# Out-projection and half-0 MLP phases: new step offsets for the normalisation and residual generators, skip rows for token block 1 prefetched into `y` slots, one more cached weight remainder

A Trainium2 kernel in Tile, reviewed for correctness before it was run.

## The reference

~~~python
import jax, jax.numpy as jnp
from jax import lax
import numpy as np
D_MODEL = 1024
BATCH = 1
SEQ = 2048
DEPTH = 1
PLE_DIM = 256
MIX_WIDTH = D_MODEL
GDN_WIDTH = MIX_WIDTH // 2
HGRN_WIDTH = MIX_WIDTH - GDN_WIDTH
HEAD_DIM = 128
GDN_HEADS = GDN_WIDTH // HEAD_DIM
HGRN_HEADS = HGRN_WIDTH // HEAD_DIM
CONV_WIDTH = 4
GDN_CHUNK = 64
HGRN_CHUNK = 16
D_FF = 4 * D_MODEL
EPS = 1e-6
OFF_GDN_QKV = 0
OFF_GDN_Z = OFF_GDN_QKV + 3 * GDN_WIDTH
OFF_GDN_A = OFF_GDN_Z + GDN_WIDTH
OFF_GDN_B = OFF_GDN_A + GDN_HEADS
OFF_HG_F = OFF_GDN_B + GDN_HEADS
OFF_HG_I = OFF_HG_F + HGRN_WIDTH
OFF_HG_Q = OFF_HG_I + HGRN_WIDTH
OFF_HG_G = OFF_HG_Q + HGRN_WIDTH
IN_COLS = OFF_HG_G + HGRN_WIDTH
kernel_name = 'hymba_gdn_hgrn2_sandwich_ple'
def rms_norm(x, w):
    xf = x.astype(jnp.float32)
    xf = xf * lax.rsqrt(jnp.mean(xf * xf, axis=-1, keepdims=True) + EPS)
    return (xf * w.astype(jnp.float32)).astype(x.dtype)
def gated_head_norm(o, w, z):
    o = o * lax.rsqrt(jnp.mean(o * o, axis=-1, keepdims=True) + EPS)
    return o * w.astype(jnp.float32) * jax.nn.silu(z)
def l2norm(t):
    return t * lax.rsqrt(jnp.sum(t * t, axis=-1, keepdims=True) + EPS)
def causal_depthwise_conv(x, w):
    k_w = w.shape[0]
    xp = jnp.pad(x, ((0, 0), (k_w - 1, 0), (0, 0)))
    return lax.conv_general_dilated(xp, w[:, None, :], window_strides=(1,), padding='VALID',
                                    dimension_numbers=('NWC', 'WIO', 'NWC'),
                                    feature_group_count=x.shape[-1])
def gated_delta_rule_chunked(q, k, v, g, beta):
    bsz, t_len, nh, dk = q.shape
    dv = v.shape[-1]
    c = GDN_CHUNK
    n = t_len // c
    q = q * (dk ** -0.5)
    q, k, v = (t.transpose(0, 2, 1, 3).reshape(bsz, nh, n, c, t.shape[-1]) for t in (q, k, v))
    g, beta = (t.transpose(0, 2, 1).reshape(bsz, nh, n, c) for t in (g, beta))
    gc = jnp.cumsum(g, axis=-1)
    causal = jnp.tril(jnp.ones((c, c), bool))
    strict = jnp.tril(jnp.ones((c, c), bool), -1)
    decay = jnp.exp(jnp.where(causal, gc[..., :, None] - gc[..., None, :], -jnp.inf))
    k_beta = k * beta[..., None]
    v_beta = v * beta[..., None]
    lmat = jnp.einsum('bhncd,bhnsd->bhncs', k_beta, k) * decay
    a_mat = jnp.eye(c, dtype=jnp.float32) + jnp.where(strict, lmat, 0.0)
    solve = lambda rhs: lax.linalg.triangular_solve(a_mat, rhs, left_side=True, lower=True,
                                                    unit_diagonal=True)
    u = solve(v_beta)
    w = solve(k_beta * jnp.exp(gc)[..., None])
    qk = jnp.einsum('bhncd,bhnsd->bhncs', q, k) * decay
    qg = q * jnp.exp(gc)[..., None]
    k_tail = k * jnp.exp(gc[..., -1:] - gc)[..., None]
    chunk_decay = jnp.exp(gc[..., -1])
    xs = tuple(jnp.moveaxis(t, 2, 0) for t in (u, w, qk, qg, k_tail, chunk_decay))
    def step(s, inp):
        u_n, w_n, qk_n, qg_n, kt_n, cd_n = inp
        v_new = u_n - jnp.einsum('bhcd,bhde->bhce', w_n, s)
        o = jnp.einsum('bhcd,bhde->bhce', qg_n, s) + jnp.einsum('bhcs,bhse->bhce', qk_n, v_new)
        s = s * cd_n[..., None, None] + jnp.einsum('bhcd,bhce->bhde', kt_n, v_new)
        return s, o
    s0 = jnp.zeros((bsz, nh, dk, dv), jnp.float32)
    _, o = lax.scan(step, s0, xs)
    return o.transpose(1, 0, 3, 2, 4).reshape(bsz, t_len, nh, dv)
def hgrn2_chunked(q, k, v, log_f):
    bsz, t_len, nh, dk = q.shape
    dv = v.shape[-1]
    c = HGRN_CHUNK
    n = t_len // c
    to_chunks = lambda t: jnp.moveaxis(t.reshape(bsz, n, c, nh, t.shape[-1]), 1, 0)
    bc = jnp.cumsum(to_chunks(log_f), axis=2)
    causal = jnp.tril(jnp.ones((c, c), bool))[None, :, :, None, None]
    def step(s, inp):
        q_n, k_n, v_n, b_n = inp
        pair = jnp.exp(jnp.where(causal, b_n[:, :, None] - b_n[:, None, :], -jnp.inf))
        att = jnp.einsum('bihd,bjhd,bijhd->bhij', q_n, k_n, pair)
        o = jnp.einsum('bhij,bjhe->bihe', att, v_n) + jnp.einsum('bihd,bhde->bihe', q_n * jnp.exp(b_n), s)
        b_last = b_n[:, -1]
        s = s * jnp.exp(b_last)[..., None] + jnp.einsum('bjhd,bjhe->bhde',
                                                         k_n * jnp.exp(b_last[:, None] - b_n), v_n)
        return s, o
    s0 = jnp.zeros((bsz, nh, dk, dv), jnp.float32)
    _, o = lax.scan(step, s0, (to_chunks(q), to_chunks(k), to_chunks(v), bc))
    return jnp.moveaxis(o, 0, 1).reshape(bsz, t_len, nh, dv)
def setup_inputs(seed: int = 0) -> dict:
    key = jax.random.key(seed)
    ks = jax.random.split(key, 20)
    f32 = jnp.float32
    nrm = lambda k, shape, scale: scale * jax.random.normal(k, shape, f32)
    gain = lambda k, shape: 1.0 + 0.02 * jax.random.normal(k, shape, f32)
    return {
        'x': jax.random.normal(ks[0], (BATCH, SEQ, D_MODEL), f32),
        'p': jax.random.normal(ks[1], (DEPTH, BATCH, SEQ, PLE_DIM), f32),
        'pre_mix_norm': gain(ks[2], (DEPTH, D_MODEL)),
        'w_in': nrm(ks[3], (DEPTH, D_MODEL, IN_COLS), D_MODEL ** -0.5),
        'gdn_conv': nrm(ks[4], (DEPTH, CONV_WIDTH, 3 * GDN_WIDTH), CONV_WIDTH ** -0.5),
        'gdn_a_log': jnp.log(jax.random.uniform(ks[5], (DEPTH, GDN_HEADS), f32, 1.0, 16.0)),
        'gdn_dt_bias': nrm(ks[6], (DEPTH, GDN_HEADS), 0.1),
        'gdn_norm': gain(ks[7], (DEPTH, HEAD_DIM)),
        'hgrn_lb_logits': nrm(ks[8], (DEPTH, HGRN_WIDTH), 1.0),
        'hgrn_norm': gain(ks[9], (DEPTH, HEAD_DIM)),
        'w_out': nrm(ks[10], (DEPTH, MIX_WIDTH, D_MODEL), MIX_WIDTH ** -0.5),
        'post_mix_norm': gain(ks[11], (DEPTH, D_MODEL)),
        'pre_mlp_norm': gain(ks[12], (DEPTH, D_MODEL)),
        'w_mlp_up': nrm(ks[13], (DEPTH, D_MODEL, D_FF), D_MODEL ** -0.5),
        'w_mlp_down': nrm(ks[14], (DEPTH, D_FF, D_MODEL), D_FF ** -0.5),
        'post_mlp_norm': gain(ks[15], (DEPTH, D_MODEL)),
        'w_ple_proj': nrm(ks[16], (DEPTH, PLE_DIM, D_MODEL), PLE_DIM ** -0.5),
        'ple_norm': gain(ks[17], (DEPTH, D_MODEL)),
        'w_ple_gate': nrm(ks[18], (DEPTH, D_MODEL, D_MODEL), D_MODEL ** -0.5),
    }
def reference(x, p, pre_mix_norm, w_in, gdn_conv, gdn_a_log, gdn_dt_bias, gdn_norm,
              hgrn_lb_logits, hgrn_norm, w_out, post_mix_norm, pre_mlp_norm, w_mlp_up,
              w_mlp_down, post_mlp_norm, w_ple_proj, ple_norm, w_ple_gate):
    f32 = jnp.float32
    bsz, t_len, _ = x.shape
    lb_cum = jnp.cumsum(jax.nn.softmax(hgrn_lb_logits.astype(f32), axis=0), axis=0)
    lower_bounds = lb_cum - lb_cum[0:1]
    h = x
    for i in range(DEPTH):
        hn = rms_norm(h, pre_mix_norm[i])
        proj = jnp.einsum('btd,dc->btc', hn, w_in[i]).astype(f32)
        qkv = proj[..., OFF_GDN_QKV:OFF_GDN_Z]
        z_gdn = proj[..., OFF_GDN_Z:OFF_GDN_A].reshape(bsz, t_len, GDN_HEADS, HEAD_DIM)
        a_gdn = proj[..., OFF_GDN_A:OFF_GDN_B]
        b_gdn = proj[..., OFF_GDN_B:OFF_HG_F]
        f_pre = proj[..., OFF_HG_F:OFF_HG_I].reshape(bsz, t_len, HGRN_HEADS, HEAD_DIM)
        i_hg = proj[..., OFF_HG_I:OFF_HG_Q].reshape(bsz, t_len, HGRN_HEADS, HEAD_DIM)
        q_hg = proj[..., OFF_HG_Q:OFF_HG_G].reshape(bsz, t_len, HGRN_HEADS, HEAD_DIM)
        g_hg = proj[..., OFF_HG_G:IN_COLS].reshape(bsz, t_len, HGRN_HEADS, HEAD_DIM)
        qkv = jax.nn.silu(causal_depthwise_conv(qkv, gdn_conv[i].astype(f32)))
        q_a, k_a, v_a = jnp.split(qkv, 3, axis=-1)
        q_a = l2norm(q_a.reshape(bsz, t_len, GDN_HEADS, HEAD_DIM))
        k_a = l2norm(k_a.reshape(bsz, t_len, GDN_HEADS, HEAD_DIM))
        v_a = v_a.reshape(bsz, t_len, GDN_HEADS, HEAD_DIM)
        beta = jax.nn.sigmoid(b_gdn)
        g_dec = -jnp.exp(gdn_a_log[i].astype(f32)) * jax.nn.softplus(a_gdn + gdn_dt_bias[i].astype(f32))
        o_a = gated_delta_rule_chunked(q_a, k_a, v_a, g_dec, beta)
        o_a = gated_head_norm(o_a, gdn_norm[i], z_gdn)
        lb = lower_bounds[i].reshape(HGRN_HEADS, HEAD_DIM)
        log_f = jnp.logaddexp(jax.nn.log_sigmoid(f_pre), jnp.log(lb) + jax.nn.log_sigmoid(-f_pre))
        k_b = (1.0 - lb) * jax.nn.sigmoid(-f_pre)
        o_b = hgrn2_chunked(jax.nn.silu(q_hg), k_b, i_hg, log_f)
        o_b = gated_head_norm(o_b, hgrn_norm[i], g_hg)
        mix = jnp.concatenate([o_a.reshape(bsz, t_len, GDN_WIDTH),
                               o_b.reshape(bsz, t_len, HGRN_WIDTH)], axis=-1).astype(h.dtype)
        mix_out = jnp.einsum('btc,cd->btd', mix, w_out[i])
        h = h + rms_norm(mix_out, post_mix_norm[i])
        u = jnp.einsum('btd,df->btf', rms_norm(h, pre_mlp_norm[i]), w_mlp_up[i])
        y = jnp.einsum('btf,fd->btd', jnp.square(jax.nn.relu(u)), w_mlp_down[i])
        h = h + rms_norm(y, post_mlp_norm[i])
        e = rms_norm(jnp.einsum('bte,ed->btd', p[i], w_ple_proj[i]), ple_norm[i])
        gate = jax.nn.sigmoid(jnp.einsum('btd,de->bte', h, w_ple_gate[i]))
        h = h + e * gate
    return h
_drawn_inputs = setup_inputs
def setup_inputs(seed=0):
    import zlib
    import numpy as np
    out = dict(_drawn_inputs(seed))
    spreads = {}
    factors = {'gdn_a_log': 4.188,
     'gdn_dt_bias': 8.0,
     'gdn_norm': 21.2,
     'hgrn_norm': 15.867,
     'post_mix_norm': 10.544,
     'pre_mlp_norm': 14.339,
     'post_mlp_norm': 18.501,
     'ple_norm': 36.394}
    for name, (base, spread) in spreads.items():
        noise = np.random.default_rng([zlib.crc32(name.encode()), seed]).standard_normal(out[name].shape)
        drawn = base * np.exp(spread * noise) if base else spread * noise
        out[name] = __import__('jax').numpy.asarray(drawn.astype(out[name].dtype))
    for name, factor in factors.items():
        out[name] = (out[name] * factor).astype(out[name].dtype)
    return out
~~~

## The kernel before

This version passed the check below.

Parts that the change does not touch are left out, as marked.

~~~python
from contextlib import ExitStack
from functools import partial
import numpy as np
import concourse.bass as bass
import concourse.tile as tile
from concourse import mybir
from concourse._compat import with_exitstack
F32 = mybir.dt.float32
F32R = mybir.dt.float32r
BF16 = mybir.dt.bfloat16
U32 = mybir.dt.uint32
AF = mybir.ActivationFunctionType
ALU = mybir.AluOpType
AX = mybir.AxisListType
PSUM = bass.MemoryType.PSUM
DRAM = bass.MemoryType.DRAM
P = 128
T = 2048
D = 1024
KD = D // P
QT = 512
NQ = T // QT
NC = QT // P
FF = 4096
PLE = 256
EPS = 1e-6
LEVELS = (1, 2, 4, 8, 16, 32, 64)
SB = 32
NB = P // SB
GR = P // (NC * NB)
GC = SB // GR
R_PREMIX, R_POSTMIX, R_PREMLP, R_POSTMLP, R_PLE = 0, 8, 16, 24, 32
R_GNORM, R_HNORM, R_LB, R_CONV = 40, 41, 42, 46
N_ROWS = R_CONV + 48
C_IDENT, C_NEG, C_UNIT, C_MASK = 0, 1, 3, 4
N_CONST = C_MASK + len(LEVELS)
OUT_STEPS = (1, 5) + tuple(range(7, 15)) + (15, 25)
MLP_STEPS = (1, 5) + tuple(range(7, 25, 2))
A_STEPS = ((3, 6, 7, 8, 9, 10, 12, 14) + tuple(range(16, 24)) + (24, 26, 28, 30, 32, 34, 36)
           + tuple(o for c in range(38, 50, 3) for o in (c, c + 1.5, c + 2))
           + (50, 52, 54, 56, 57, 58, 60, 61))
I_STEPS = (22,)
B_STEPS = (24, 26, 28, 30, 32, 34, 36, 38, 40, 42, 43, 44, 45, 46, 48, 50, 52, 53, 54, 56, 57)
A_AHEAD = (-8, -6)
A_LAST = (A_STEPS[:16] + (24, 25, 27, 28, 29, 30, 31) + tuple(range(32, 44))
          + (44, 46, 48, 49, 50, 51, 53, 54))
B_LAST = tuple(range(24, 38)) + (39, 41, 42, 43, 44, 46, 47)
LAST = 44
# ... lines 49 to 64 left out
def trunk(ctx, tc, x, xT, pT, vecs, w_in, w_ab, gdn_a_log, gdn_dt_bias, w_out, w_up, w_down,
          w_ple, w_gate, consts, out):
    nc = tc.nc
    V, S, G, PE = nc.vector, nc.scalar, nc.gpsimd, nc.tensor
    c0 = ctx.enter_context(tc.tile_pool(name="c0", bufs=1))
    ra = ctx.enter_context(tc.tile_pool(name="ra", bufs=10))
    wctx = ctx.enter_context(ExitStack())
    wp = wctx.enter_context(tc.tile_pool(name="wp", bufs=3, side="right"))
    st = ctx.enter_context(tc.tile_pool(name="st", bufs=2))
    cp = ctx.enter_context(tc.tile_pool(name="cp", bufs=1))
    ones = cp.tile([P, P], F32R, name="ones")
    sm = ctx.enter_context(tc.tile_pool(name="sm", bufs=3))
    sm.tile([P, 16], F32, tag="pad", name="pad", bufs=1)
    dr = ctx.enter_context(tc.tile_pool(name="dr", bufs=1, space=DRAM))
    pm = ctx.enter_context(tc.tile_pool(name="pm", bufs=2, space=PSUM))
    pp = ctx.enter_context(tc.tile_pool(name="pp", bufs=4, space=PSUM))
    ph = pp
    po = ctx.enter_context(tc.tile_pool(name="po", bufs=2, space=PSUM))
    def bank(name, pool=None):
        return (pool or pm).tile([P, QT], F32, tag="ps", name=name)
    def blk(c):
        return slice(c * P, (c + 1) * P)
    mixers = ctx.enter_context(ExitStack())
    cm = mixers.enter_context(tc.tile_pool(name="cm", bufs=1))
    cst = cm.tile([P, N_CONST, P], F32, name="cst")
    rows = cp.tile([N_ROWS, P], F32, name="rows")
    dec = c0.tile([4, 2], F32, name="dec")
# ... lines 92 to 95 left out
    cols = cp.tile([P, N_ROWS], F32, name="cols")
    ple_w = c0.tile([P, KD], F32, name="ple_w")
# ... lines 98 to 100 left out
    lb = c0.tile([P, 4], F32, name="lb")
    lb1 = c0.tile([P, 4], F32, name="lb1")
    ha = c0.tile([P, 4], F32, name="ha")
    hna = c0.tile([P, 4], F32, name="hna")
    hb = c0.tile([P, 4], F32, name="hb")
    nexpa = c0.tile([4, 1], F32, name="nexpa")
# ... lines 107 to 121 left out
    mhalf = c0.tile([P, NC], F32, name="mhalf")
    V.memset(mhalf, -0.5)
    one = cm.tile([P, P], F32, name="one")
# ... lines 125 to 131 left out
    def weights(name, src, k=KD):
        w = wp.tile([P, 2, k, P], F32R, tag="whl", name=f"w_{name}")
        raw = wp.tile([P, k, P], F32, tag="raw", name=f"raw_{name}", bufs=2)
# ... lines 135 to 138 left out
    def keep(key, w):
        c = dr.tile([P, 2 * KD * P], F32, name=f"cache_{key}")
        nc.sync.dma_start(c, w.bitcast(F32).rearrange("p h k n -> p (h k n)"))
        cached[key] = c
    def reload(key, name):
        w = wp.tile([P, 2, KD, P], F32R, tag="whl", name=f"w_{name}")
# ... lines 145 to 155 left out
    def operand(pool, src, name, scale=None, rsb=None, raw=None, stage=None):
        if raw is None:
            raw = stage.tile([P, QT], F32, tag="ld", name=f"raw_{name}", bufs=2)
# ... lines 159 to 161 left out
        t = pool.tile([P, 2, QT], F32R, tag="ring", name=name)
# ... lines 163 to 169 left out
    def squares(acc, src, k, name, eng=V):
        if acc is None:
            acc = st.tile([P, QT], F32, tag="acc", name=f"acc_{name}", bufs=3)
            S.activation(acc, src, AF.Square)
        else:
            sq = st.tile([P, QT], F32, tag="sq", name=f"sq_{name}_{k}", bufs=1)
# ... lines 176 to 178 left out
    def spread(m, name):
        rd = dr.tile([1, QT], F32, name=f"rd_{name}")
        nc.sync.dma_start(rd.rearrange("o (p n) -> (o p) n", n=NC), m)
        return rd
    def spread_load(rd, name, pool=None, tag="rsb", bufs=2):
        rsb = (pool or st).tile([P, QT], F32, tag=tag, name=f"rsb_{name}", bufs=bufs)
        nc.sync.dma_start(rsb, rd.broadcast_to([P, QT]))
        return rsb
    def row_norm(acc, scale, eps, name):
        out = []
        for _ in norm_steps(acc, scale, eps, name, out.append):
            pass
        return out[0]
    def tok(q):
        return slice(q * QT, (q + 1) * QT)
    mixd = [[dr.tile([P, QT], F32, name=f"mixd{q}_{k}") for k in range(KD)] for q in range(NQ)]
    h1d = [[dr.tile([P, QT], F32, name=f"h1d{q}_{k}") for k in range(KD)] for q in range(NQ)]
    h2d = [[dr.tile([P, QT], F32, name=f"h2d{q}_{k}") for k in range(KD)] for q in range(NQ)]
    ed = [[dr.tile([P, QT], F32, name=f"ed{q}_{k}") for k in range(KD)] for q in range(NQ)]
    ple_r = [None] * NQ
    def norm_steps(acc, scale, eps, name, done, pool=None):
        hl = st.tile([P, 2, QT], F32R, tag="hl", name=f"hl_{name}", bufs=1)
        split(hl, V, acc)
        yield
        ps = bank(f"nrm_{name}", pool or pp)
        PE.matmul(ps, ones, hl[:, 0, :], start=True, stop=False)
        PE.matmul(ps, ones, hl[:, 1, :], start=False, stop=True)
        row = acc[0:1, :]
        S.activation(row, ps[0:1, :], AF.Copy)
        sd = dr.tile([1, QT], F32, name=f"sd_{name}")
        nc.sync.dma_start(sd, row)
        yield
        m = sm.tile([P, NC], F32, tag="m", name=f"m_{name}")
# ... lines 212 to 216 left out
        rd = dr.tile([1, QT], F32, name=f"rd_{name}")
        nc.sync.dma_start(rd.rearrange("o (p n) -> (o p) n", n=NC), m)
        done(rd)
    def stage_ple(i, name):
        raw = wp.tile([P, KD, P], F32, tag="raw", name=f"raw_{name}", bufs=2)
        nc.sync.dma_start(raw.rearrange("p (d k) n -> p d k n", k=2),
                          w_ple[4 * i : 4 * i + 4].rearrange("d p k n -> p d k n"))
        def ready(eng):
            w = wp.tile([P, 2, KD, P], F32R, tag="whl", name=f"w_{name}")
# ... lines 226 to 228 left out
            return w
        return ready
    def embed_tile(q, d, w, pt, accs, pool, bufs):
        ps = bank(f"mme_{q}_{d}")
        project(ps, w[:, :, 2 * (d % 4) : 2 * (d % 4) + 2], pt)
        e = pool.tile([P, QT], F32, tag="ld", name=f"e{q}_{d}", bufs=bufs)
        S.activation(e, ps, AF.Copy)
        accs[q] = squares(accs[q], ps, d, f"e{q}")
        return lambda: nc.sync.dma_start(ed[q][d], e)
    ctx.enter_context(tc.manual_schedule(engines={mybir.EngineType.PE}))
    x_r, xts, accs = {}, {0: []}, {0: None, 1: None}
# ... lines 240 to 244 left out
    def mix_operands(q):
        xin[q] = []
        for k in range(KD):
            t = next_pool().tile([P, 2, QT], F32R, tag="ring", name=f"mixT{q}_{k}")
            nc.sync.dma_start(plain(t), mixd[q][k])
            split_in_place(t)
            xin[q].append(t)
            yield
    order = [(q, d) for q in range(NQ) for d in range(KD)]
    staged_out, ready, rests, RAW, RESTS = {}, {}, {}, 3, 5
    def stage_out(j):
        if j < len(order) and (order[j][0] < RAW or order[j][1] < RESTS):
            raw = wp.tile([P, KD, P], F32, tag="raw", name=f"raw_out{j}", bufs=2)
            nc.sync.dma_start(raw, w_out[order[j][1]])
            staged_out[j] = raw
    def ready_out(j):
        if j >= len(order):
            return
        q, d = order[j]
        if j not in staged_out:
            ready[j] = reload(f"out{d}", f"out{j}")
            return
        w = ready[j] = wp.tile([P, 2, KD, P], F32R, tag="whl", name=f"w_out{j}")
        raw = staged_out.pop(j)
        if q < RAW:
            split(w, V, raw)
        else:
            nc.sync.dma_start(w[:, 1].bitcast(F32), rests[d])
            S.activation(w[:, 0], raw, AF.Copy)
        if q == 0 and d < RESTS:
            rests[d] = dr.tile([P, KD, P], F32, name=f"rest{d}")
            nc.sync.dma_start(rests[d], w[:, 1].bitcast(F32))
        elif q == 0:
            keep(f"out{d}", w)
    clock, agenda = [0], {}
    def tick():
        for gen in agenda.pop(clock[0], ()):
            next(gen, None)
        clock[0] += 1
    def half():
        for gen in agenda.pop(clock[0] - 0.5, ()):
            next(gen, None)
    with ExitStack() as ectx:
        es = ectx.enter_context(tc.tile_pool(name="es", bufs=1))
        with tc.manual_schedule(engines={mybir.EngineType.SP}):
            ple0 = stage_ple(0, "plea0")
            praw = [es.tile([P, 2, QT], F32, name=f"praw{q}") for q in range(2)]
            nc.sync.dma_start(praw[0], pT[:, tok(0)].rearrange("(k p) t -> p k t", p=P))
            rows4 = x[tok(0), :].rearrange("(p c) d -> p c d", c=NC)
            xs = es.tile([P, NC, D], F32, name="xs")
            for c in range(0, NC, 2):
# ... lines 296 to 299 left out
            nc.sync.dma_start(dec[:, 1:2], gdn_dt_bias.rearrange("o h -> h o"))
            nc.sync.dma_start(praw[1], pT[:, tok(1)].rearrange("(k p) t -> p k t", p=P))
            ple1 = stage_ple(1, "plea1")
            xraw = es.tile([P, KD, QT], F32, name="xraw")
            for k in range(0, KD, 2):
                nc.sync.dma_start(xraw[:, k : k + 2],
                                  xT[k * P : (k + 2) * P, tok(0)].rearrange("(k p) t -> p k t", p=P))
            nc.sync.dma_start(cst[:, C_NEG:], consts[:, C_NEG:])
            ple = [ple0(V), None]
            pts = [[operand(ra, None, f"pT{q}_{k}", raw=praw[q][:, k]) for k in range(2)] for q in range(1)]
            ss = c0.tile([P, NC], F32, tag="ss", name="ss_x0", bufs=2)
# ... lines 311 to 315 left out
            for d in range(4):
                stores.append(embed_tile(0, d, ple[0], pts[0], accs, es, 6))
                if d == 1:
                    vectors()
            pts.append([operand(ra, None, f"pT1_{k}", raw=praw[1][:, k]) for k in range(2)])
            ple[1] = ple1(V)
            x_r[0] = spread(ss, "x0")
# ... lines 323 to 331 left out
    with mixers as mctx:
        mp = mctx.enter_context(tc.tile_pool(name="mp", bufs=1))
        m2 = mctx.enter_context(tc.tile_pool(name="m2", bufs=2))
        def flat(t):
            return t.rearrange("p a b -> p (a b)")
        def mt(name, tag, bufs=1, shape=(P, NC, P)):
            return mp.tile(list(shape), F32, tag=tag, name=name, bufs=bufs)
        hist = mp.tile([P, 12, 3], F32, name="hist")
        bound = mp.tile([P, 12, 3], F32, name="bound")
        V.memset(bound, 0.0)
        um = {lev: mp.tile([P, NC // 2, P], F32, name=f"um{lev}") for lev in (5, 6)}
        part = {lev: mp.tile([P, NC // 2, P], F32, name=f"part{lev}") for lev in (5, 6)}
        xt_full = mp.tile([P, NC, P], F32, name="xt_full")
# ... lines 345 to 347 left out
        for h in range(8):
            s0 = mp.tile([P, P], F32, tag=f"S{h}", name=f"S{h}_0", bufs=2)
            V.memset(s0, 0.0)
            state[h] = s0
        def x_scale(q):
            ss2 = sm.tile([P, 2, NC], F32, tag="ss2", name=f"ss2_x{q}")
            rows4 = x[tok(q), :].rearrange("(p c) d -> p c d", c=NC)
            halves, loaded = [(c, a) for c in range(NC) for a in range(2)], []
            for i in range(len(halves) + 1):
                if i < len(halves):
                    c, a = halves[i]
                    t = m2.tile([P, QT], F32, tag="ld", name=f"xs{q}_{c}_{a}", bufs=2)
# ... lines 360 to 366 left out
            ss = c0.tile([P, NC], F32, tag="ss", name=f"ss_x{q}", bufs=2)
# ... lines 368 to 372 left out
        def stage(name, src, k=KD):
            raw = wp.tile([P, k, P], F32, tag="raw", name=f"raw_{name}", bufs=2)
            nc.sync.dma_start(raw, src)
            def ready():
                w = wp.tile([P, 2, k, P], F32R, tag="whl", name=f"w_{name}")
# ... lines 378 to 380 left out
        def decays(ps, q):
            gb = mt(f"gb_{q}", "gb", 1, (36, QT))
            sp = m2.tile([4, QT], F32, tag="tmp", name=f"sp_{q}")
            se = m2.tile([4, QT], F32, tag="th", name=f"se_{q}")
# ... lines 385 to 395 left out
            gd = dr.tile([4, QT], F32, name=f"gd{q}")
# ... lines 397 to 406 left out
            gcol = sm.tile([P, NC, 36], F32, tag="gcol", name=f"gcol_{q}", bufs=2)
# ... lines 408 to 410 left out
        def boundary():
            w = cols[:, R_CONV : R_CONV + 36].rearrange("p (t j) -> p t j", t=3)
            V.tensor_tensor(bound, hist, w[:, 0, :, None].broadcast_to([P, 12, 3]), ALU.mult)
            for tap, n in ((1, 2), (2, 1)):
                t = sm.tile([P, 12, n], F32, tag="bt", name=f"bt{tap}", bufs=1)
                V.tensor_tensor(t, hist[:, :, tap:], w[:, tap, :, None].broadcast_to([P, 12, n]), ALU.mult)
                V.tensor_tensor(bound[:, :, :n], bound[:, :, :n], t, ALU.add)
        def conv_silu(ps, j, name, tag, bufs, back):
            acc = m2.tile([P, QT], F32, tag="tmp", name=f"acc_{name}")
# ... lines 420 to 425 left out
            y = m2.tile([P, QT], F32, tag=tag, name=f"y_{name}", bufs=bufs)
# ... lines 427 to 440 left out
        def even(t):
            return t.rearrange("p (n two i) -> p n two i", two=2, i=P)[:, :, 0]
        def turned(src, name, pool=None):
            ps = bank(f"t_{name}", pool)
            for c in range(NC):
                PE.transpose(ps[:, blk(c)], src[:, blk(c)], ident)
            return ps
        def gate(ps, name):
            zt = m2.tile([P, QT], F32, tag="zt", name=f"zt_{name}", bufs=4)
            S.activation(zt, ps, AF.Silu)
            return zt
        def finish(q, h, pso, zt, extra, eps, n):
            og = st.tile([P, QT], F32, tag="late", name=f"og_{n}")
            sq = st.tile([P, QT], F32, tag="acc", name=f"osq_{n}", bufs=3)
# ... lines 455 to 469 left out
        def gdn_mixer(q, h, live):
# ... lines 471 to 477 left out
            cd = sm.tile([P, NC], F32, tag="cd", name=f"cd_{n}")
            tail = sm.tile([P, NC], F32, tag="tail", name=f"tail_{n}")
# ... lines 480 to 490 left out
            ssk = sm.tile([P, NC], F32, tag="ssk", name=f"ssk_{n}")
            rk = sm.tile([P, NC], F32, tag="rk", name=f"rk_{n}")
            cc = sm.tile([P, NC], F32, tag="cc", name=f"cc_{n}")
            ncc = sm.tile([P, NC], F32, tag="ncc", name=f"ncc_{n}")
            inv = sm.tile([P, NC], F32, tag="inv", name=f"inv_{n}")
            psk = turned(kT, f"k{n}", pp)
            ktail = mt(f"kt_{n}", "ktail", 2)
            for c in range(NC):
                junk = m2.tile([P, P], BF16, tag="jk", name=f"jk_{n}_{c}")
# ... lines 500 to 513 left out
            q2 = m2.tile([P, QT], F32, tag="q2", name=f"q2_{n}")
# ... lines 515 to 537 left out
            ud = dr.tile([NC, NB, SB, SB], F32, name=f"ud_{n}")
# ... lines 539 to 567 left out
            xd = dr.tile([NC, NB, SB, SB], F32, name=f"xd_{n}")
# ... lines 569 to 614 left out
            for c in range(NC):
# ... lines 616 to 618 left out
                r = m2.tile([P, P], F32, tag="r", name=f"r_{n}_{c}", bufs=1)
# ... lines 620 to 623 left out
                w = m2.tile([P, P], F32, tag="w", name=f"w_{n}_{c}")
# ... lines 625 to 628 left out
                s2 = mp.tile([P, P], F32, tag=f"S{h}", name=f"S_{n}_{c}", bufs=2)
# ... lines 630 to 634 left out
            yield from finish(q, h, pso, live.pop("z"), q2, EPS * EPS * P, n)
        def side(t, n, s, late):
            h = n // 2
            return bass.AP(t.tensor, t.offset + (s if late else 0),
                           [list(t.ap[0]), [h - s if late else h + s, 2], [2 * s, h // (2 * s)], [1, s]])
        def side_of_chunks(t, s, late):
            return bass.AP(t.tensor, t.offset + (s if late else 0),
                           [list(t.ap[0]), [QT // 2 - s if late else QT // 2 + s, 2], [P, 2], [2 * s, P // (2 * s)], [1, s]])
        def fold(dst, src, func, scale=1.0):
            for odd in range(2):
                t = src.rearrange("p (n two t) -> p n two t", two=2, t=P)[:, :, odd]
                S.activation(dst[:, odd * QT // 2 : (odd + 1) * QT // 2].rearrange("p (n t) -> p n t", t=P),
                             t[:, :, ::-1] if odd else t, func, scale=scale)
        def hgrn_mixer(q, h, live):
# ... lines 649 to 668 left out
            for lev, s in enumerate(LEVELS):
# ... lines 670 to 695 left out
                if 2 * s < P:
                    keys = m2.tile([P, QT // 2], F32, tag="keys", name=f"keys_{n}_{lev}")
# ... lines 698 to 712 left out
            for c in range(NC):
# ... lines 714 to 718 left out
                s2 = mp.tile([P, P], F32, tag=f"S{4 + h}", name=f"S_{n}_{c}", bufs=2)
# ... lines 720 to 733 left out
        def to_f(ps, q, h, g, b):
            n = f"h{q}_{h}"
            th = m2.tile([P, QT], F32, tag="th", name=f"th_{n}")
            fold(th, ps, AF.Tanh, 0.5)
            f = m2.tile([P, QT], F32, tag="f", name=f"f_{n}", bufs=1)
            qk = m2.tile([P, 2, QT], F32, tag="qk", name=f"qk_{n}")
# ... lines 740 to 742 left out
        def to_i(ps, q, h, g, b):
            iT = m2.tile([P, QT], F32, tag="tmp", name=f"iT_h{q}_{h}")
            fold(iT, ps, AF.Copy)
            b["i"] = iT
        def turn_i(q, h, b):
            n = f"h{q}_{h}"
            v = m2.tile([P, NC, P], F32, tag="v", name=f"v_{n}", bufs=2)
# ... lines 750 to 756 left out
        KINDS = ((4, to_k), (0, to_q), (8, to_v), (12, to_z), (16, to_f), (20, to_i), (24, to_hq), (28, to_hg))
# ... lines 758 to 767 left out
        STEPS = SPT = 3
# ... lines 769 to 792 left out
        def load_x(q):
            rsb = spread_load(x_r[q], f"x{q}", m2, "rsx", 1)
            raws = {}
            def load(k):
                raws[k] = m2.tile([P, QT], F32, tag="ld", name=f"raw_xt{q}_{k}", bufs=2)
# ... lines 798 to 800 left out
            def ready(k):
                t = ra.tile([P, 2, QT], F32R, tag="ring", name=f"xt{q}_{k}")
# ... lines 803 to 808 left out
            for k in (2, 4):
                t = wp.tile([P, 2, QT], F32, tag="raw", name=f"raw_xt{q}_{k}", bufs=2)
# ... lines 811 to 825 left out
        def down_sums(g):
            a = [wp.tile([P, 2, QT], F32, tag="raw", name=f"wd{g}_{i}", bufs=2) for i in range(2)]
# ... lines 828 to 837 left out
            for i, names in enumerate((("2", "3"), ("4", "1"))):
                c = dr.tile([P, 2 * QT], F32, name=f"sumd{g}_{i}")
# ... lines 840 to 921 left out
    second.append(ctx.enter_context(tc.tile_pool(name="rb", bufs=18, reuse_waits="tile")))
    f2 = ctx.enter_context(tc.tile_pool(name="f2", bufs=1, reuse_waits="tile"))
    octx = ctx.enter_context(ExitStack())
    tp = octx.enter_context(tc.tile_pool(name="tp", bufs=2, reuse_waits="tile"))
    beat = [0]
    def later(gen, offsets):
        for o in offsets:
            agenda.setdefault(clock[0] + o, []).append(gen)
    def mm(ps, a, b, start, stop):
        if beat[0] % 8 == 0:
# ... lines 932 to 934 left out
    def product(ps, w, xt, start=True, stop=True):
# ... lines 936 to 939 left out
        for i, (a, b) in enumerate(terms):
            mm(ps, a, b, start and i == 0, stop and i == n - 1)
    def columns(*tiles):
        return [(t[:, 0, k, :], t[:, 1, k, :]) for t in tiles for k in range(t.shape[2])]
    def ytile(name):
        return f2.tile([P, QT], F32, tag="y", name=name, bufs=16)
    def late(src, name):
        t = st.tile([P, QT], F32, tag="late", name=name)
        nc.sync.dma_start(t, src)
        return t
    h1_r = [None] * NQ
    def rstd_steps(acc, scale, eps, name, done, pool=None, home=None, wait=False):
        hl = st.tile([P, 2, QT], F32R, tag="hl", name=f"hl_{name}", bufs=1)
        split(hl, V, acc)
        yield
        ps = bank(f"nrm_{name}", pool or pp)
        PE.matmul(ps, ones, hl[:, 0, :], start=True, stop=False)
        PE.matmul(ps, ones, hl[:, 1, :], start=False, stop=True)
        r = home() if home else st.tile([P, QT], F32, tag="rsb", name=f"r_{name}", bufs=2)
        t = st.tile([P, QT], F32, tag="sq", name=f"rr_{name}", bufs=1)
# ... lines 960 to 969 left out
    def row_of(rows, q):
        def store(r):
            rows[q] = dr.tile([1, QT], F32, name=f"row{len(kept_rows)}")
            kept_rows.append(rows[q])
            nc.sync.dma_start(rows[q], r[0:1, :])
        return store
    kept_rows = []
    def residual(q, y_of, rsb, skip, gain, dst, name, sums=None):
        xk = late(skip(0), f"x{name}{q}_0")
        y = y_of(0)
        total, put = None, None
        for d in range(KD):
            yield
            if put:
                nc.sync.dma_start(*put)
            if d + 1 < KD:
                nxt, ynxt = late(skip(d + 1), f"x{name}{q}_{d + 1}"), y_of(d + 1)
            V.scalar_tensor_tensor(y, y, col(gain + d), rsb, ALU.mult, ALU.mult)
            V.tensor_tensor(y, y, xk, ALU.add)
            put = dst[d], y
            if sums is not None:
                total = squares(total, y, d, f"{sums}{q}")
            xk, y = nxt, ynxt
        yield
        nc.sync.dma_start(*put)
        return total
    def normed(q, ys, acc, skip, gain, dst, name, sums=None, pool=None):
        rd = []
        yield from rstd_steps(acc, 1.0 / D, EPS, f"{name}{q}", rd.append, pool)
        total = yield from residual(q, lambda d: ys[d], rd[0], skip, gain, dst, name, sums)
        if sums is not None:
            yield from rstd_steps(total, 1.0 / D, EPS, f"{sums}{q}", partial(h1_r.__setitem__, q), pool,
                                  lambda: tp.tile([P, QT], F32, tag="rsn", name=f"rn{q}"))
    o_r = {}
    def passed(q):
        rsb = spread_load(o_r[q], f"po{q}")
        def y_of(d):
            y = ytile(f"yp{q}_{d}")
            nc.sync.dma_start(y, yod[q][d])
            return y
        total = yield from residual(q, y_of, rsb, lambda d: xT[blk(d), tok(q)], R_POSTMIX, h1d[q], "p", "h")
        yield from rstd_steps(total, 1.0 / D, EPS, f"h{q}", row_of(h1_r, q), po, wait=True)
    def summed(q):
        total, y = None, late(yod[q][0], f"ys{q}_0")
        for d in range(KD):
            yield
            nxt = late(yod[q][d + 1], f"ys{q}_{d + 1}") if d + 1 < KD else None
            total = squares(total, y, d, f"o{q}")
            y = nxt
        yield
        yield from rstd_steps(total, 1.0 / D, EPS, f"o{q}", row_of(o_r, q), po, wait=True)
    yod = {q: [dr.tile([P, QT], F32, name=f"yod{q}_{d}") for d in range(KD)] for q in (2, 3)}
    def run(gen):
# ... lines 1023 to 1025 left out
    def moving(half, n, k, raw):
        x = next_pool().tile([P, 2, QT], F32R, tag="ring", name=f"t{n}_{half}_{k}")
        split(x, V, raw)
        tops[half][n].append(x)
    def start_operands(half):
        tops[half] = {n: [] for n in ("11", "3", "1", "2", "21", "4", "22")}
    first_b = {}
    def early_operands():
        start_operands(0)
        for k in range(KD // 2):
            for n, kk in (("11", k), ("21", k + KD // 2)):
                b = first_b[kk] = ytile(f"be_{kk}")
                nc.sync.dma_start(b, h1d[0][kk])
                V.scalar_tensor_tensor(b, b, col(R_PREMLP + kk), h1_r[0], ALU.mult, ALU.mult)
                moving(0, n, k, b)
                yield
    def up_operands(half, rsb):
        qs = (2 * half, 2 * half + 1)
        early = half in tops
        if not early:
            start_operands(half)
        for k in range(KD // 2):
            n = f"{half}_{k}"
            b11, b21, b12, b22, t3, t2, t4 = (once(lambda i=i: ytile(f"b{i}_{n}")) for i in range(7))
            if early:
                b11, b21 = (lambda k=k: first_b[k]), (lambda k=k: first_b[k + KD // 2])
            for b, s, kk in ((b12, 1, k), (b22, 1, k + KD // 2), (b11, 0, k), (b21, 0, k + KD // 2)):
                if early and s == 0:
                    continue
                nc.sync.dma_start(b(), h1d[qs[s]][kk])
                V.scalar_tensor_tensor(b(), b(), col(R_PREMLP + kk), rsb[s], ALU.mult, ALU.mult)
            yield
            if not early:
# ... lines 1059 to 1074 left out
    def once(make):
        kept = []
        def get():
            if not kept:
                kept.append(make())
            return kept[0]
        return get
# ... lines 1082 to 1085 left out
    def two_blocks(*them):
        w = wp.tile([P, 2, KD, P], F32R, tag="whl", name=f"w_u{them[0][0]}")
# ... lines 1088 to 1092 left out
    for j, (q, d) in enumerate(order):
        if d == 0:
            ys, acc = [], None
            if q < 2:
                later(mix_operands(q + 1), range(2, 18, 2))
            if q == 1:
                later(mix_operands(3), range(17, 25))
        ready_out(j + 2)
        stage_out(j + 3)
        if j == len(order) - 5:
            u_raw = [wp.tile([P, 2, QT], F32, tag="raw", name=f"u_raw{i}", bufs=2) for i in range(2)]
            a1, a2 = w_up[0], w_up[FF // P // 2]
            for t, i, src in ((u_raw[0], 0, a1[:, : KD // 2]), (u_raw[1], 1, a1[:, KD // 2 :]),
                              (u_raw[0], 1, a2[:, : KD // 2]), (u_raw[1], 0, a2[:, KD // 2 :])):
                nc.sync.dma_start(t[:, i].rearrange("p (k n) -> p k n", n=P), src)
        if j == len(order) - 2:
            two_blocks(("11", u_raw[0][:, 0]), ("12", u_raw[1][:, 1]))
# ... lines 1110 to 1112 left out
            V.tensor_tensor(s1, s1, a21, ALU.add)
            V.tensor_tensor(a21, a11, a21, ALU.subtract)
            u_block("3", b22, a21)
        if (q, d) == (2, 1):
            early = early_operands()
            later(early, range(11, 11 + KD))
        if prep is None and h1_r[1] is not None:
            run(early)
            prep = up_operands(0, h1_r)
            later(prep, range(0, 24, 1))
        if j in held:
            ps = held.pop(j)
        else:
            ps = bank(f"mmo_{q}_{d}", pp)
            product(ps, columns(ready.pop(j)), xin[q])
        y = ytile(f"yo{q}_{d}") if q < 2 else tp.tile([P, QT], F32, tag="stg", name=f"yo{q}_{d}")
        S.activation(y, ps, AF.Copy)
        if q < 2:
            acc = squares(acc, ps, d, f"o{q}")
        else:
            nc.sync.dma_start(yod[q][d], y)
        ys.append(y)
        if d == KD - 1 and q < 2:
            later(normed(q, ys, acc, lambda d, q=q: xT[blk(d), tok(q)], R_POSTMIX, h1d[q], "o", "h"), OUT_STEPS)
    b2 = two_blocks(("1", s1), None)
    V.tensor_tensor(a11, s1, a11, ALU.subtract)
    u_block("2", b2, a11)
    V.tensor_tensor(s4, s4, a11, ALU.subtract)
    u_block("4", wp.tile([P, 2, KD // 2, P], F32R, tag="raw", name="w_u4", bufs=2), s4)
# ... lines 1142 to 1145 left out
    def block(name):
        return bp[0].tile([P, 2, KD // 2, P], F32R, tag="blk", name=name)
    NG = FF // P // 2
    def up_weights(half, g, x, ahead=False):
# ... lines 1150 to 1152 left out
        a = {}
        for k, src in (("11", a1[:, :kh]), ("21", a2[:, :kh]), ("22", a2[:, kh:]), ("12", a1[:, kh:])):
            a[k] = ytile(f"a{k}_{n}")
            nc.sync.dma_start(a[k].rearrange("p (k n) -> p k n", n=P), src)
        yield
        def to(k, raw):
            x[k] = block(f"wu{k}_{n}")
            split(x[k].rearrange("p h k n -> p h (k n)"), V, raw)
        if ahead:
            s1, s2, s4 = (ytile(f"s{i}_{n}") for i in (1, 2, 4))
            V.tensor_tensor(s1, a["21"], a["22"], ALU.add)
            V.tensor_tensor(a["21"], a["11"], a["21"], ALU.subtract)
# ... lines 1165 to 1171 left out
        to("11", a["11"])
        s1 = ytile(f"s1_{n}")
        V.tensor_tensor(s1, a["21"], a["22"], ALU.add)
        V.tensor_tensor(a["21"], a["11"], a["21"], ALU.subtract)
        yield
        to("12", a["12"])
        s2 = ytile(f"s2_{n}")
        V.tensor_tensor(s2, s1, a["11"], ALU.subtract)
        yield
# ... lines 1181 to 1184 left out
        to("22", a["22"])
        s4 = ytile(f"s4_{n}")
        V.tensor_tensor(s4, a["12"], s2, ALU.subtract)
        yield
        to("1", s1)
        to("4", s4)
    STRASSEN_DOWN = True
    hidd = {}
    def keep_hidden(half, g, n, t):
        hidd[half, n, g] = dr.tile([P, QT], F32, name=f"hid{n}_{half}_{g}")
        nc.sync.dma_start(hidd[half, n, g], t)
    def down_quadrant(i, j, g):
        return w_down[blk(g + NG * j), i * D // 2 : (i + 1) * D // 2]
    def hidden(half, g, c):
        n = f"{half}_{g}"
# ... lines 1200 to 1265 left out
    if STRASSEN_DOWN:
        DOWN = (("11", "11"), ("12", "21"), ("2", "2"), ("3", "3"), ("22", "4"), ("1", "1"), ("4", "22"))
    else:
        DOWN = (("11", "11"), ("12", "21"), ("21", "11"), ("22", "21"), ("11", "12"), ("12", "22"), ("21", "12"),
                ("22", "22"))
    ND = len(DOWN) * NG
    LOOK = 3
    ring = {}
    def down_pair(half, j):
# ... lines 1275 to 1278 left out
        a = bp[0].tile([P, 2, QT], F32R, tag="blk", name=f"da_{half}_{j}")
# ... lines 1280 to 1286 left out
        b = bp[0].tile([P, 2, QT], F32R, tag="blk", name=f"db_{half}_{j}")
# ... lines 1288 to 1295 left out
    def down(half, between):
# ... lines 1297 to 1299 left out
        def close(s, tiles):
            for d, t in enumerate(tiles):
                acc[s] = squares(acc[s], t, f"{len(y)}_{d}", f"y{qs[s]}", G)
        def end(s, pool):
            ys = y["11"] + y["21"] if s == 0 else y["12"] + y["22"]
            later(normed(qs[s], ys, acc[s], lambda d, q=qs[s]: h1d[q][d], R_POSTMLP, h2d[qs[s]], "y", pool=pool),
                  MLP_STEPS)
        def copies(ps, n):
            y[n] = [ytile(f"y{n}_{half}_{d}") for d in range(4)]
            for t, b in zip(y[n], ps):
                S.activation(t, b, AF.Copy)
        def sums(ps, n, m):
            new = y[m] if n == m else [ytile(f"y{n}_{half}_{d}") for d in range(4)]
            for t, u, b in zip(new, y[m], ps):
                V.tensor_tensor(t, u, b, ALU.add)
            y[n] = new
        for i, (wn, hn) in enumerate(DOWN):
# ... lines 1317 to 1333 left out
            if STRASSEN_DOWN:
# ... lines 1335 to 1339 left out
                elif i == 2:
                    sums(ps, "u", "u")
                elif i == 3:
                    sums(ps, "22", "u")
                elif i == 4:
                    sums(ps, "21", "22")
                    close(0, y["21"])
                    end(0, pp)
                elif i == 5:
                    sums(ps, "22", "22")
                    sums(ps, "u", "u")
                    close(1, y["22"])
                else:
                    sums(ps, "u", "u")
                    y["12"] = y["u"]
                    close(1, y["12"])
# ... lines 1356 to 1362 left out
    def gate_operands(q):
        xin[q] = []
        for k in range(KD):
            t = next_pool().tile([P, 2, QT], F32R, tag="ring", name=f"h2T{q}_{k}")
            nc.sync.dma_start(plain(t), h2d[q][k])
            split_in_place(t)
            xin[q].append(t)
            yield
    gated = {}
    def gate_weights(half, d):
# ... lines 1373 to 1377 left out
        for k in range(2):
            raw = ytile(f"rg_{half}_{d}_{k}")
            nc.sync.dma_start(raw.rearrange("p (k n) -> p k n", n=P), w_gate[d][:, k * KD // 2 : (k + 1) * KD // 2])
            t = block(f"wg_{half}_{d}_{k}")
            split(t.rearrange("p h k n -> p h (k n)"), V, raw)
            gated[half, d].append(t)
    def first_gates():
        for d in range(2):
# ... lines 1386 to 1392 left out
    bp.append(ctx.enter_context(tc.tile_pool(name="bp", bufs=10, side="right", reuse_waits="tile")))
    run(gen)
    x = nxt
    for half in range(2):
        for g in range(NG):
            if half == 0 and g == 0:
                continue
            between = {}
# ... lines 1401 to 1404 left out
            else:
                pairs = down_pairs(half)
                between = {i: [pairs] for i in (2, 4, 6)}
            if half == 0 and g in (2, 6):
                later(summed((g + 2) // 4 + 1), list(range(2, 20, 2)) + [20, 24, 28])
            if half == 0 and g in (5, 9):
                later(passed((g + 3) // 4), list(range(2, 38, 4)) + [40, 46, 50])
            up(half, g, x, between)
            x = nxt
        if half == 0:
# ... lines 1415 to 1418 left out
            for i in range(ND - 4, ND - 67, -3):
                between.setdefault(i, []).append(ops)
        else:
            gen = first_gates()
            between = {i: [gen] for i in (3, 1)}
            ops = [gate_operands(0), gate_operands(1)]
            for n, o in enumerate(ops):
                for i in range(56 - 8 * n, 56 - 8 * n - 9, -1):
                    between.setdefault(i, []).append(o)
        down(half, between)
        for v in between.values():
# ... lines 1430 to 1432 left out
    def embedded(q, d, rsb):
        t = bp[0].tile([P, 2, QT], F32, tag="blk", name=f"eg{q}_{d}")
        nc.sync.dma_start(t[:, 0], ed[q][d])
        V.scalar_tensor_tensor(t[:, 0], t[:, 0], ple_w[:, d : d + 1], rsb, ALU.mult, ALU.mult)
        return t
    rsb = {q: spread_load(ple_r[q], f"pg{q}", None, "acc", 3) for q in (0, 1)}
    es, puts = {(q, 0): embedded(q, 0, rsb[q]) for q in (0, 1)}, []
    for half in range(2):
        qs = (2 * half, 2 * half + 1)
        if half == 0:
            later(gate_operands(2), range(8, 24, 2))
            later(gate_operands(3), range(32, 48, 2))
        for d in range(KD):
            w = gated.pop((half, d))
            for a in puts:
                nc.sync.dma_start(*a)
            puts = []
            if d + 1 == KD and half == 0:
                rsb = {q: spread_load(ple_r[q], f"pg{q}", None, "acc", 3) for q in (2, 3)}
            for s, q in enumerate(qs):
                parts = [slice(0, QT)] if (q, d) != (NQ - 1, KD - 1) else [slice(0, QT // 2), slice(QT // 2, QT)]
                banks = []
                for i, at in enumerate(parts):
                    ps = bank(f"mmg_{q}_{d}_{i}", pp)[:, : at.stop - at.start]
                    product(ps, columns(*w), [x[:, :, at] for x in xin[q]])
                    banks.append((at, ps))
                nq, nd = (q, d + 1) if d + 1 < KD else (q + 2, 0)
                if nq < NQ:
                    es[nq, nd] = embedded(nq, nd, rsb[nq])
                t = es.pop((q, d))
                for at, ps in banks:
                    e, th = t[:, 0, at], t[:, 1, at]
# ... lines 1465 to 1467 left out
                    V.tensor_tensor(th, th, xin[q][d][:, 1, at], ALU.add)
                    puts.append((out[blk(d), q * QT + at.start : q * QT + at.stop], th))
                if s == 0:
                    gate_weights(half, d + 2)
# ... lines 1472 to 1479 left out
def kernel(x, p, pre_mix_norm, w_in, gdn_conv, gdn_a_log, gdn_dt_bias, gdn_norm, hgrn_lb_logits,
# ... lines 1481 to 1501 left out
    for name, v in given:
        v = np.ascontiguousarray(v)
        arrays[f"in_{name}_dram"] = v
        args.append(nc.dram_tensor(f"in_{name}_dram", v.shape, mybir.dt.from_np(v.dtype),
                                   kind="ExternalInput").ap())
    args.append(nc.dram_tensor("out_0_dram", (D, T), F32, kind="ExternalOutput").ap())
# ... lines 1508 to 1512 left out
~~~

## The change

The change spreads the background vector and DMA work of the out-projection phase more evenly under the matmuls. The residual for token block 0 now advances every second tick. The skip input for block 1 is loaded ahead into `y` tiles that block 0 has given back, so that block 1's residual does not wait on its loads. A sixth out-projection weight is rebuilt from raw data plus a stored remainder, and the deferred norms of blocks 2 and 3 get new places among the MLP-up groups.

~~~diff
--- before.py
+++ after.py
@@ -33,9 +33,9 @@
 R_GNORM, R_HNORM, R_LB, R_CONV = 40, 41, 42, 46
 N_ROWS = R_CONV + 48
 C_IDENT, C_NEG, C_UNIT, C_MASK = 0, 1, 3, 4
 N_CONST = C_MASK + len(LEVELS)
-OUT_STEPS = (1, 5) + tuple(range(7, 15)) + (15, 25)
+OUT_STEPS = ((1, 5) + tuple(range(7, 23, 2)) + (23, 33), (1, 5) + tuple(range(7, 15)) + (15, 25))
 MLP_STEPS = (1, 5) + tuple(range(7, 25, 2))
 A_STEPS = ((3, 6, 7, 8, 9, 10, 12, 14) + tuple(range(16, 24)) + (24, 26, 28, 30, 32, 34, 36)
            + tuple(o for c in range(38, 50, 3) for o in (c, c + 1.5, c + 2))
            + (50, 52, 54, 56, 57, 58, 60, 61))
@@ -250,9 +250,9 @@
             split_in_place(t)
             xin[q].append(t)
             yield
     order = [(q, d) for q in range(NQ) for d in range(KD)]
-    staged_out, ready, rests, RAW, RESTS = {}, {}, {}, 3, 5
+    staged_out, ready, rests, RAW, RESTS = {}, {}, {}, 3, 6
     def stage_out(j):
         if j < len(order) and (order[j][0] < RAW or order[j][1] < RESTS):
             raw = wp.tile([P, KD, P], F32, tag="raw", name=f"raw_out{j}", bufs=2)
             nc.sync.dma_start(raw, w_out[order[j][1]])
@@ -973,9 +973,9 @@
             kept_rows.append(rows[q])
             nc.sync.dma_start(rows[q], r[0:1, :])
         return store
     kept_rows = []
-    def residual(q, y_of, rsb, skip, gain, dst, name, sums=None):
+    def residual(q, y_of, rsb, skip, gain, dst, name, sums=None, late=late):
         xk = late(skip(0), f"x{name}{q}_0")
         y = y_of(0)
         total, put = None, None
         for d in range(KD):
@@ -992,12 +992,12 @@
             xk, y = nxt, ynxt
         yield
         nc.sync.dma_start(*put)
         return total
-    def normed(q, ys, acc, skip, gain, dst, name, sums=None, pool=None):
+    def normed(q, ys, acc, skip, gain, dst, name, sums=None, pool=None, late=late):
         rd = []
         yield from rstd_steps(acc, 1.0 / D, EPS, f"{name}{q}", rd.append, pool)
-        total = yield from residual(q, lambda d: ys[d], rd[0], skip, gain, dst, name, sums)
+        total = yield from residual(q, lambda d: ys[d], rd[0], skip, gain, dst, name, sums, late)
         if sums is not None:
             yield from rstd_steps(total, 1.0 / D, EPS, f"{sums}{q}", partial(h1_r.__setitem__, q), pool,
                                   lambda: tp.tile([P, QT], F32, tag="rsn", name=f"rn{q}"))
     o_r = {}
@@ -1028,8 +1028,16 @@
         split(x, V, raw)
         tops[half][n].append(x)
     def start_operands(half):
         tops[half] = {n: [] for n in ("11", "3", "1", "2", "21", "4", "22")}
+    x_ahead = []
+    def load_skip():
+        for d in range(KD):
+            x_ahead.append(ytile(f"xa_{d}"))
+            nc.sync.dma_start(x_ahead[d], xT[blk(d), tok(1)])
+            yield
+    def ready_x(src, name):
+        return x_ahead.pop(0)
     first_b = {}
     def early_operands():
         start_operands(0)
         for k in range(KD // 2):
@@ -1112,8 +1120,10 @@
             b22 = two_blocks(("22", s1), None)
             V.tensor_tensor(s1, s1, a21, ALU.add)
             V.tensor_tensor(a21, a11, a21, ALU.subtract)
             u_block("3", b22, a21)
+        if (q, d) == (2, 0):
+            later(load_skip(), (0, 0, 1, 1, 2, 2, 3, 3))
         if (q, d) == (2, 1):
             early = early_operands()
             later(early, range(11, 11 + KD))
         if prep is None and h1_r[1] is not None:
@@ -1132,9 +1142,10 @@
         else:
             nc.sync.dma_start(yod[q][d], y)
         ys.append(y)
         if d == KD - 1 and q < 2:
-            later(normed(q, ys, acc, lambda d, q=q: xT[blk(d), tok(q)], R_POSTMIX, h1d[q], "o", "h"), OUT_STEPS)
+            later(normed(q, ys, acc, lambda d, q=q: xT[blk(d), tok(q)], R_POSTMIX, h1d[q], "o", "h",
+                         late=ready_x if q else late), OUT_STEPS[q])
     b2 = two_blocks(("1", s1), None)
     V.tensor_tensor(a11, s1, a11, ALU.subtract)
     u_block("2", b2, a11)
     V.tensor_tensor(s4, s4, a11, ALU.subtract)
@@ -1404,12 +1415,13 @@
                 between = {i: [gen] for i in range(7)}
             else:
                 pairs = down_pairs(half)
                 between = {i: [pairs] for i in (2, 4, 6)}
-            if half == 0 and g in (2, 6):
-                later(summed((g + 2) // 4 + 1), list(range(2, 20, 2)) + [20, 24, 28])
-            if half == 0 and g in (5, 9):
-                later(passed((g + 3) // 4), list(range(2, 38, 4)) + [40, 46, 50])
+            if half == 0 and g in (1, 8):
+                later(summed(2 + g // 8), list(range(2, 20, 2)) + [20, 29, 31])
+            if half == 0 and g in (4, 11):
+                later(passed(2 + g // 11), list(range(2, 38, 4)) + [40, 46, 50] if g == 4 else
+                      list(range(2, 29, 3)) + [31, 39, 43])
             up(half, g, x, between)
             x = nxt
         if half == 0:
             x, nxt = {}, {}
~~~

## The check

The check is the build for the chip, then a run in the instruction-level simulator with its race detector on. The run must end, and the outputs must be finite and agree with the reference within bounds. The ways it can end:

A. it passes
B. a data race: two accesses to the same memory (SBUF, PSUM or DRAM) that nothing orders, a PSUM bank conflict among them
C. a semaphore race: a wait that different increments can meet, or an increment or clear that is not ordered with a wait and can change what the wait sees
D. deadlock or hang: instructions wait on each other for ever, whether the build finds the cycle, the simulator stops, or the run times out
E. NaN or inf turns up in an output or on the way
F. wrong values: finite, but they differ from the reference by more than the check allows
G. a read of memory that was never written or still holds another tile's data, or an access out of bounds
H. the build refuses the kernel: no space, an operand or instruction that the hardware rules do not allow, or a check of the builder such as low-precision accumulation
I. the chip stops the program with an error

## The review, before the run

**Clock.** `mm` acts on `beat[0] % 8 == 0`. A full product over eight k tiles with three hi/lo terms is 24 matmuls, so 3 ticks per product and 24 per token block. The term list and the tick call are elided. The 48-tick span of the two `gate_operands` ranges and `SPT = 3` agree with this count. Let C0 be the clock when `normed(0)` is queued; `normed(1)` is queued at C1 = C0+24.

**Generator step counts.** `normed` with `sums` needs 12 resumptions:
- #1 splits `hl_o`.
- #2 does the norm matmul and the first skip load.
- #3–#10 are d = 0..7.
- #11 does the last store and splits `hl_h`.
- #12 does the second norm matmul and sets `h1_r`.

Both `OUT_STEPS` entries have 12 offsets. `summed` and `passed` also need 12, and each new list has 12.

**Least trusted place: the `hl` slot.** `rstd_steps` allocates `st.tile([P, 2, QT], F32R, tag="hl", ..., bufs=1)`, writes it in one step and lets PE read it in the next. PE runs in written order because of `tc.manual_schedule(engines={mybir.EngineType.PE})`. The new offsets for block 0 end in `(23, 33)`:
- C0+23: `hl_h0` is written and takes the only slot.
- C0+25 (C1+1): `hl_o1` is to be written and needs that slot.
- C0+29 (C1+5): PE matmul `nrm_o1` reads `hl_o1`.
- C0+33: PE matmul `nrm_h0` reads `hl_h0`, which is what frees the slot.

`nrm_o1` waits for `hl_o1`, and `hl_o1` waits for the release of `hl_h0`. That release waits for `nrm_h0`, which stands behind `nrm_o1` in the fixed PE order. This is a cycle. Reordering on VectorE cannot break it, because the `hl` tiles are first written in code order and PE is pinned.

The old offsets ended in `(15, 25)`. `nrm_h0` then fell on C0+25, the same tick as the `hl_o1` split. `normed(0)` was queued first in that agenda entry, so its matmul was emitted before the split and before `nrm_o1`. Stretching by eight ticks loses this. It would need 32 ticks in block 1, and eight products give 24. Products in `held` cannot help, since fewer ticks only brings `normed(1)` closer.

**Prefetch into `y`.** The 16 slots hold `yo0_*` and `yo1_*`. `xa_0..7` are written at C1+0..3. The `yo0_d` stores are issued at C0+9..23, so slots come free. The first `x_ahead.pop(0)` is at C1+5, after all eight appends, so `x_ahead[d]` indexes correctly. There are eight pops for eight tiles. The rows are `xT[blk(d), tok(1)]`, the same source as before. Safe.

**`early_operands`.** It runs at C1+14..21, and `h1_r[0]` is set in the trace at C1+9. The `be_*` tiles reuse slots of `xa_*` and `yo1_*`. Safe on its own.

**`late` argument.** The default binds the existing function, and `ready_x` is defined before the loop. Safe.

**`RESTS = 6`.** `rests[5]` is written at q = 0 and read at q = 3. Index 29 is staged at j = 26 and consumed at j = 27, before `u_raw` takes both `raw` slots. Safe.

**`summed`/`passed`.** The expressions give blocks 2 and 3. One up group is 84 matmuls, or 10.5 ticks. `summed` ends at offset 31, and `passed` starts three groups later at about 33.5, so `o_r` is set. `passed(3)` ends at 43 of the 52.5 ticks left in the half's up groups. At g = 8 the tail of `passed(2)` shares the single `sq` slot with `summed(3)`, but those users sit on reorderable engines and do not close a cycle.

**Races, numerics, reads.** Tile orders the new DMAs and adds. The arithmetic is unchanged and no new unwritten read appears.

Chances: A 9%, B 1%, C 1%, D 84%, E 1%, F 1%, G 1%, H 2%, I 0%.

Forecast: D

## The result

The version deadlocked.

~~~text
DeadlockException: Deadlock detected!
Tile hl_o1_13052 (needed by I-13053, InstActivation from kernel.py::130) is waiting for a slot of tag 'hl' of pool 'st' (bufs=1); all of that tag's slots are held by hl_h0_13010.
Tile w_out20_13131 (needed by I-13132, InstActivation from kernel.py::130) is waiting for a slot of tag 'whl' of pool 'wp' (bufs=3); all of that tag's slots are held by w_out17_12973, w_out18_13030, w_out19_13082.
Tile raw_out22_13177 (needed by I-13178, InstDMACopy from kernel.py::258) is waiting for a slot of tag 'raw' of pool 'wp' (bufs=2); all of that tag's slots are held by raw_out20_13085, raw_out21_13134.
Tile be_0_13277 (needed by I-13278, InstDMACopy from kernel.py::1046) is waiting for a slot of tag 'y' of pool 'f2' (bufs=16); all of that tag's slots are held by xa_0_13040, xa_1_13042, xa_2_13055, xa_3_13057, xa_4_13067, xa_5_13069, xa_6_13088, xa_7_13090, yo1_0_12647, yo1_1_12699, yo1_2_12748, yo1_3_12803, yo1_4_12854, yo1_5_12913, yo1_6_12968, yo1_7_13025.
If the tiles on a line above must be live at the same time, raise bufs= for their tag or give some of them another tag.
  line 1520, in kernel: with tile.TileContext(nc) as tc:
~~~

## The repair

A later version passed the same check. Against the failing version:

~~~diff
--- before.py
+++ after.py
@@ -28,19 +28,19 @@
 SB = 32
 NB = P // SB
 GR = P // (NC * NB)
 GC = SB // GR
 R_PREMIX, R_POSTMIX, R_PREMLP, R_POSTMLP, R_PLE = 0, 8, 16, 24, 32
 R_GNORM, R_HNORM, R_LB, R_CONV = 40, 41, 42, 46
 N_ROWS = R_CONV + 48
 C_IDENT, C_NEG, C_UNIT, C_MASK = 0, 1, 3, 4
 N_CONST = C_MASK + len(LEVELS)
-OUT_STEPS = ((1, 5) + tuple(range(7, 23, 2)) + (23, 33), (1, 5) + tuple(range(7, 15)) + (15, 25))
+OUT_STEPS = ((1, 4) + tuple(range(6, 22, 2)) + (21, 24), (2, 6) + tuple(range(7, 15)) + (15, 25))
 MLP_STEPS = (1, 5) + tuple(range(7, 25, 2))
 A_STEPS = ((3, 6, 7, 8, 9, 10, 12, 14) + tuple(range(16, 24)) + (24, 26, 28, 30, 32, 34, 36)
            + tuple(o for c in range(38, 50, 3) for o in (c, c + 1.5, c + 2))
            + (50, 52, 54, 56, 57, 58, 60, 61))
 I_STEPS = (22,)
 B_STEPS = (24, 26, 28, 30, 32, 34, 36, 38, 40, 42, 43, 44, 45, 46, 48, 50, 52, 53, 54, 56, 57)
 A_AHEAD = (-8, -6)
 A_LAST = (A_STEPS[:16] + (24, 25, 27, 28, 29, 30, 31) + tuple(range(32, 44))
           + (44, 46, 48, 49, 50, 51, 53, 54))
~~~

## Why

**The lines.** `rstd_steps` takes `hl = st.tile([P, 2, QT], F32R, tag="hl", name=f"hl_{name}", bufs=1)`, writes it in one step, and reads it with two PE matmuls in the next. Each `normed` generator with `sums` does this twice: first for its `o` norm, then for its `h` norm. The change gave block 0 the offsets `(1, 5) + tuple(range(7, 23, 2)) + (23, 33)`, while block 1 still starts with `(1, 5)`.

**Code order.** Let C0 be the clock when `normed(0)` is queued. Block 1 is queued 24 ticks later: eight products of 24 matmuls, one tick per eight.
- C0+23: `hl_h0` is first written. This is the holder.
- C0+25: `hl_o1` is to be written. This is the waiter, later in code order.
- C0+29: PE matmuls `nrm_o1` read `hl_o1`.
- C0+33: PE matmuls `nrm_h0` read `hl_h0`. Only after them is the slot free.

`hl_o1` waits for `hl_h0` to be released. That release waits for `nrm_h0`. PE is pinned to written order by `tc.manual_schedule(engines={mybir.EngineType.PE})`, so `nrm_h0` stands behind `nrm_o1`. `nrm_o1` in turn waits for `hl_o1`, which closes the cycle.

**The message fits this count.** `hl_h0_13010` precedes `yo1_7_13025`, so it was traced during block 1's last product. `hl_o1_13052` lies between `xa_1_13042` and `xa_2_13055`. `load_skip` places that pair of loads at C1+0 and C1+1, and `normed(1)`, queued earlier, runs first at C1+1. `xa_6_13088` follows `w_out19_13082`, so the fourth tick falls in the next product. That confirms three ticks per product.

**The other three lines are consequences.**
- `nrm_o1` at C1+5 is the third tick of product j = 17, so the end of that product is stuck behind it. `w_out17` is not released, `w_out18` and `w_out19` are unused, and `w_out20` finds no `whl` slot.
- `raw_out20` cannot be split into `w_out20`, so `raw_out22` waits.
- The eight `xa` and eight `yo1` tiles are given back by block 1's residual, which needs `nrm_o1`'s result. So `be_0` waits.

**Why the earlier version passed.** Its block 0 ended in `(15, 25)`. `nrm_h0` fell on C0+25, four ticks before `nrm_o1` at C0+29, so it stood ahead of `nrm_o1` on PE. It shared its tick with the `hl_o1` split, and `normed(0)` came first in that agenda entry.

**The repair.** Only `OUT_STEPS` changes. Block 0 now ends in `(21, 24)`, so `nrm_h0` is emitted at C0+24. Block 1 starts with `(2, 6)`, so `hl_o1` is written at C0+26 and read at C0+30. The holder's last reader now precedes both the waiter and the waiter's matmul. This cures the order; no check is relaxed and `bufs=1` stays.

The part that counts is 33 becoming 24. By the same count, an offset of 25 with block 1 unchanged would keep the old order (not run). Moving block 1 from `(1, 5)` to `(2, 6)` adds slack that the order does not need. The shifts to `(1, 4)` and `range(6, 22, 2)` belong to re-spacing the residual around the earlier end and do not break the cycle themselves.

The prefetch, `RESTS = 6`, the new `summed`/`passed` offsets and the 16 `y` slots are the same in the failing and the passing version, so they are not the fault.

**Not settled.** The tick call in `mm` and the PE queue are not printed. The order of the two norm matmuls is read from the offsets, backed by the tile numbers and the repair. Whether `bufs=2` for `hl` would fit was not run.

## On a chip

The build stops here, so no program reaches the chip. If the same waits were emitted, the chip would hang: the code pins the order on PE, and the Trainium skill's page "TensorE: Matmul & The Clock Gate" says that matmuls start and complete in program order, so nothing could let the later norm matmul pass the blocked one.

## The review in hindsight

The review was right. The step that decided it was to put both generators on one clock and list the four events on the single `hl` slot: written at C0+23, wanted at C0+25, read by `nrm_o1` at C0+29, freed only by `nrm_h0` at C0+33. Joined to the pinned PE order, this gave the cycle, and the tool named the same pair, `hl_o1` waiting on `hl_h0`.

For the old offsets the review noted: "`nrm_h0` then fell on C0+25, the same tick as the `hl_o1` split". That tie was not the whole margin: the cycle needs `nrm_h0` behind `nrm_o1`, and `nrm_o1` came at C0+29. For the same reason the review's 32 ticks are too many. With 28 ticks in block 1, `nrm_h0` at C0+33 would share its tick with `nrm_o1` and be emitted first. The 24 available fall short of either figure.

The prefetch was called safe. The `y` line in the message does not contradict that, since the passing version kept the prefetch and the 16 slots. The weight put on the tie and the figure of 32 do not bear on the result.

## What to carry to other kernels

When step offsets of background generators are stretched, put every generator that can overlap on one clock and list, for each `bufs=1` tag, the first write and the last read of each tile. If one engine is pinned to written order, the holder's last read on it must be emitted before the next tile's read on it. Check ties too: here, steps on the same tick run in the order in which they were queued. In a deadlock message with several lines, look for the line whose holder is freed by an instruction behind the waiter's own reader, since the others may only follow from it.
